# A change to a kernel

A Trainium2 kernel in Tile for eight cores. Each change is traced through the code before it is run; then its result is given, and at the end why.

## The inputs

From the reference program:

~~~python
D_MODEL = 1024
BATCH = 1
SEQ = 512
DEPTH = 1
N_HEADS = 8
HEAD_DIM = 64
N_KV = 2
GQA = N_HEADS // N_KV
CMP_BLOCK = 32
CMP_STRIDE = 16
SLC_BLOCK = 64
N_SLC = 16
WINDOW = 512
Q_BLOCK = 128
SLC_Q_BLOCK = 64
FORCE_SCORE = 1e4
SCALE = 1.0 / math.sqrt(HEAD_DIM)
CONV_WIDTH = D_MODEL
CONV_K = 3
D_FF = 4 * D_MODEL
EPS = 1e-6
NEG_INF = -1e30
QW = N_HEADS * HEAD_DIM
KVW = N_KV * HEAD_DIM
SPLITS = (QW, KVW, KVW, KVW, KVW, KVW, KVW, 3 * N_HEADS,
          CONV_WIDTH, CONV_WIDTH, CONV_WIDTH, D_MODEL, D_MODEL)
PROJ_WIDTH = sum(SPLITS)
SPLIT_POINTS = tuple(int(v) for v in np.cumsum(SPLITS)[:-1])
kernel_name = "hybrid_nsa_shortconv_gated_block"
_drawn_inputs = setup_float32
def setup_float32(seed: int = 0) -> dict:
    key = jax.random.key(0)
    ks = jax.random.split(key, 16)
    nrm = jax.random.normal
    L = DEPTH
    return {
        "x": nrm(ks[0], (BATCH, SEQ, D_MODEL), jnp.float32),
        "norm1_g": 1.0 + 0.1 * nrm(ks[1], (L, D_MODEL), jnp.float32),
        "w_in": nrm(ks[2], (L, D_MODEL, PROJ_WIDTH), jnp.float32) * D_MODEL ** -0.5,
        "q_norm_g": 1.0 + 0.1 * nrm(ks[3], (L, HEAD_DIM), jnp.float32),
        "k_norm_g": 1.0 + 0.1 * nrm(ks[4], (L, 3, HEAD_DIM), jnp.float32),
        "cmp_pos_k": 0.1 * nrm(ks[5], (L, CMP_BLOCK, HEAD_DIM), jnp.float32),
        "cmp_pos_v": 0.1 * nrm(ks[6], (L, CMP_BLOCK, HEAD_DIM), jnp.float32),
        "w_cmp_k": nrm(ks[7], (L, CMP_BLOCK * HEAD_DIM, HEAD_DIM), jnp.float32) * (CMP_BLOCK * HEAD_DIM) ** -0.5,
        "w_cmp_v": nrm(ks[8], (L, CMP_BLOCK * HEAD_DIM, HEAD_DIM), jnp.float32) * (CMP_BLOCK * HEAD_DIM) ** -0.5,
        "conv_w": nrm(ks[9], (L, CONV_K, CONV_WIDTH), jnp.float32) * CONV_K ** -0.5,
        "w_branch_a": nrm(ks[10], (L, QW, D_MODEL), jnp.float32) * QW ** -0.5,
        "w_branch_b": nrm(ks[11], (L, CONV_WIDTH, D_MODEL), jnp.float32) * CONV_WIDTH ** -0.5,
        "w_out": nrm(ks[12], (L, D_MODEL, D_MODEL), jnp.float32) * D_MODEL ** -0.5,
        "norm2_g": 1.0 + 0.1 * nrm(ks[13], (L, D_MODEL), jnp.float32),
        "w_up": nrm(ks[14], (L, D_MODEL, D_FF), jnp.float32) * D_MODEL ** -0.5,
        "w_down": nrm(ks[15], (L, D_FF, D_MODEL), jnp.float32) * D_FF ** -0.5,
    }
def setup_float32(seed=0):
    import zlib
    import numpy as np
    out = dict(_drawn_inputs(seed))
    spreads = {}
    factors = {'q_norm_g': 3.747, 'k_norm_g': 4.887, 'cmp_pos_k': 8.0}
    for name, (base, spread) in spreads.items():
        noise = np.random.default_rng([zlib.crc32(name.encode()), seed]).standard_normal(out[name].shape)
        drawn = base * np.exp(spread * noise) if base else spread * noise
        out[name] = __import__('jax').numpy.asarray(drawn.astype(out[name].dtype))
    for name, factor in factors.items():
        out[name] = (out[name] * factor).astype(out[name].dtype)
    return out
def setup_inputs():
    return {k: jnp.asarray(v).astype(jnp.bfloat16) for k, v in setup_float32(0).items()}
~~~

## The kernel

This version passes the check below. Parts that the changes do not touch are left out, as marked.

~~~python
import numpy as np
from concourse import bass, mybir
from concourse.kernels.custom_comms.operand import DstId, get_peer_info, remote_transfer
from concourse.masks import make_identity
from concourse.libnrt import PhysicalAddress, logical_to_physical_core_id
BF = mybir.dt.bfloat16
F = mybir.dt.float32
ALU = mybir.AluOpType
ACT = mybir.ActivationFunctionType
POOL = mybir.EngineType.Pool
EPS = 1e-6
NEG = -1e30
def input_shard_spec():
    quad = ("core_b", "hbm")
    return {
        "w_branch_a": (None, None, quad),
        "w_branch_b": (None, None, quad),
        "w_out": (None, None, quad),
        "w_up": (None, None, quad),
        "w_down": (None, quad, None),
    }
def rank_addr(arm, r):
    base = arm.logical - arm.logical % 8
    return PhysicalAddress.from_phys(logical_to_physical_core_id(base + r), node_id=arm.node_id_4)
def transfer(arm, r, src, dst, sem, mask=None):
    pa = rank_addr(arm, r)
    reach = get_peer_info(arm.pa, pa).peer_dma_mask
    return remote_transfer(
        dst_ids=[DstId(rid=pa.rid, pnc=pa.pnc)],
        dma_engine_mask=reach if mask is None else mask & reach,
        remote_sem=sem.sem,
        src=src,
        dst=dst,
    )
def a2a_masks(arm):
    masks = {}
    far = [r for r in range(8) if get_peer_info(arm.pa, rank_addr(arm, r)).peer_dma_mask != 0xFFFF]
    near = [r for r in range(8) if r not in far]
    reach = get_peer_info(arm.pa, rank_addr(arm, far[0])).peer_dma_mask
    fe = [e for e in range(16) if reach >> e & 1]
    ne = [e for e in range(16) if e not in fe]
    for n, r in enumerate(far):
        masks[r] = 1 << fe[2 * n] | 1 << fe[2 * n + 1]
    for n, r in enumerate(near):
        masks[r] = 1 << ne[2 * n] | 1 << ne[2 * n + 1]
    return masks
def consts():
    p = np.arange(128)[:, None]
    j = np.arange(512)[None, :] - 384
    d = np.where(j <= p, (j - p).astype(np.float64), NEG)
    t = 128 * np.arange(4)[None, :, None] + np.arange(128)[:, None, None]
    ce = 16 * np.arange(32)[None, None, :] + 31
    dc = np.where((t >= ce) & (ce < 512), -(t - ce).astype(np.float64), NEG).reshape(128, 128)
    slopes = np.broadcast_to(2.0 ** -(np.arange(8) + 1.0)[None, :], (128, 8))
    valid = (np.arange(128) >= 31).astype(np.float64)[:, None]
    return np.concatenate([d, dc, slopes, valid], axis=1).astype(np.float32)
def near_masks(arm, ranks):
    per = 16 // len(ranks)
    return {r: ((1 << per) - 1) << per * n for n, r in enumerate(ranks)}
def kernel(tc, ins, outs):
# ... lines 61 to 65 left out
    NCST = 512 + 128 + 8 + 1
# ... lines 67 to 72 left out
    ) as tf, tc.sbuf_pool(name="th", bufs=4) as th:
        with tc.manual_schedule():
            def T(shape, name, dt=BF, tag=None):
                return sb.tile(shape, dt, name=name, tag=tag or name)
            def TF(name):
                return tf.tile([128, 512], F, name=name, tag="f")
            def TH(name, shape=(128, 512)):
                return th.tile(list(shape), BF, name=name, tag="h")
            def bankS(name, shape=(128, 512), dt=F):
                return pss_.tile(list(shape), dt, name=name, tag="s")
            def bankT(name, shape=(128, 512), dt=F):
                return pst_.tile(list(shape), dt, name=name, tag="t")
            def fill(name, shape=(128, 512), dt=F):
                return psc_.tile(list(shape), dt, name=name, tag="c")
            def bankX(name, shape=(128, 512), dt=F):
                return psx_.tile(list(shape), dt, name=name, tag="x")
            def bankO(name, shape=(128, 512), dt=F):
                return pso_.tile(list(shape), dt, name=name, tag="o")
# ... lines 91 to 94 left out
            for _ in range(5):
                nc.tensor.matmul(warm[:], lhsT=ones[:, 0:128], rhs=ones[:], start=True, stop=True)
            def keep_warm(name, src, n):
                w = fill(name)
                p = src.shape[0]
                for _ in range(n):
                    nc.tensor.matmul(w[:, 0 : src.shape[1]], lhsT=ones[0:p, 0:128], rhs=src, start=True, stop=True)
            def rows(ap):
                return ap.rearrange("(k p) n -> p k n", p=128)
            def kvcols(p, b):
                return rows(w_in[:, bass.ds((p // 4) * 64 + (512 + 128 * b), 64)])
# ... lines 106 to 153 left out
            def load_wcv(b):
                nc.sync.dma_start(out=wcv[:, :, b, :], in_=rows(w_in[:, bass.ds((pid % 4) * 256 + (1304 + 1024 * b), 256)]))
# ... lines 156 to 166 left out
            wo = T([128, 8, 256], "wo")
            wu = T([128, 8, 1024], "wu")
            wd = T([128, 8, 4, 256], "wd")
            nc.sync.dma_start(out=wb[:], in_=rows(ins["w_branch_b"][0]))
            nc.sync.dma_start(out=wa[:], in_=rows(ins["w_branch_a"][0]))
            nc.sync.dma_start(out=wo[:], in_=rows(ins["w_out"][0]))
            def load_wu(k):
                nc.sync.dma_start(out=wu[:, k : k + 2, :], in_=rows(ins["w_up"][0][128 * k : 128 * k + 256, :]))
            load_wu(0)
            load_wu(2)
            u = T([128, 2, 258], "u")
            vc = T([32, 64], "vc")
            nc.gpsimd.memset(vc[:], 0.0)
            ZT = T([128, 4, 2, 256], "ZT")
            OT = T([128, 4, 256], "OT")
            MX = [T([128, 4, 2, 128], f"MX{c}") for c in range(2)]
            XP = [T([128, 4, 2, 128], f"XP{c}") for c in range(2)]
            DR = [[T([128, 256], f"DR{s}{h}") for h in range(2)] for s in range(4)]
            fin = [T([128, 2, 4, 256], f"fin{h}") for h in range(2)]
            coll = tc.collective(
                replica_groups=[list(range(8))],
                shared_outs=[ZT[:], OT[:], MX[0][:], MX[1][:], XP[0][:], XP[1][:], fin[0][:], fin[1][:]]
                + [DR[s][h][:] for s in (1, 2, 3) for h in range(2)],
                sems=15,
            )
            cc = coll.__enter__()
            semZ, semO, semM0, semM1, semX0, semX1, semF0, semF1, semL, *semD = cc.sems
            def send(transfers, src, block=False):
                engines = 0
                for t in transfers:
                    engines |= t.dma_engine_mask
                cc.remote_dma_fused(transfers, local_sem=semL)
                cc.wait_inc(semL, bin(engines).count("1"), acquire_for_writing=[src], block_collective=block)
            g1f = T([128, 8], "g1f", F)
            svf = T([128, 4], "svf", F)
            hf = T([128, 16], "hf", F)
            gT = bankX("gT", (128, 8), BF)
            nc.tensor.transpose(gT[:], gr[:], ident[0:8, 0:8])
            nc.vector.tensor_copy(g1f[:], gT[:])
            xg = T([128, 8, 514], "xg")
            nc.gpsimd.memset(xg[:, :, 0:2], 0.0)
            ssq = T([128, 4], "ssq", F)
            dump = T([128, 1024], "dump")
            ps_k, ps_q = bankS("ps_k"), bankS("ps_q")
            ps_kc = None
            def turn_x(t):
                xt = bankT(f"xt{t}", (128, 8, 128), BF)
                for k in range(8):
                    nc.tensor.transpose(xt[:, k, :], xn[:, t, 128 * k : 128 * k + 128], ident[:])
                nc.vector.tensor_tensor(xg[:, :, 2 + 128 * t : 130 + 128 * t], xt[:], g1f[:].unsqueeze(2).to_broadcast([128, 8, 128]), ALU.mult)
                nc.scalar.activation(dump[:], xn[:, t, :], ACT.Square, accum_out=ssq[:, t : t + 1])
            def proj(ps, w, t):
                for k in range(8):
                    nc.tensor.matmul(ps[:, 128 * t : 128 * t + 128], lhsT=w(k), rhs=xg[:, k, 2 + 128 * t : 130 + 128 * t], start=k == 0, stop=k == 7)
# ... lines 221 to 226 left out
            turn_x(3)
            nc.scalar.copy(wq[:, :, 1, :], wq[:, :, 0, :])
            proj(ps_k, wk_sw, 2)
            proj(ps_q, wq_2, 0)
            proj(ps_k, wk_sw, 3)
            nc.vector.tensor_copy(sr[:, 64:128], sr[:, 0:64])
            sv = bankO("sv", (128, 4), BF)
            nc.tensor.transpose(sv[:], sr[:], ident[0:4, 0:4])
            for t in range(1, 4):
                proj(ps_q, wq_2, t)
# ... lines 237 to 242 left out
            Dl = T([128, 4, 128], "Dl")
            nc.scalar.activation(lnr[:], ssq[:], ACT.Ln, bias=epsT[:], scale=1.0 / 1024)
            nc.scalar.activation(rT[:], lnr[:], ACT.Exp, scale=-0.5)
            nc.vector.tensor_scalar(xs[:], ssq[:], EPS, 1024 * EPS * EPS, ALU.mult, ALU.add)
            for t in range(4):
                nc.vector.tensor_scalar(De[:, t, :], ident[:], xs[:, t : t + 1], None, ALU.mult)
            nc.vector.tensor_scalar(rS[:], rT[:], 1024.0, None, ALU.mult)
            for t in range(4):
                nc.vector.tensor_scalar(Dh[:, t, :], ident[:], rS[:, t : t + 1], None, ALU.mult)
# ... lines 252 to 266 left out
            def norm_sum(pn, s2):
                nc.tensor.matmul(pn[:], lhsT=blk[:], rhs=s2[:], start=True, stop=False)
                nc.tensor.matmul(pn[:], lhsT=ones[:, 0:128], rhs=De[:].rearrange("p t q -> p (t q)"), start=False, stop=True)
            def kc_part(ks):
                for k in ks:
                    nc.tensor.matmul(ps_kc[:], lhsT=wk[:, k, 0:2, :], rhs=xg[:, k, 2:514], start=k == 0, stop=k == 7)
# ... lines 273 to 310 left out
            for i in range(4):
                Ps[i] = T([128, 2, 128 * (i + 1)], f"P{i}")
                nms[i] = T([128, 2], f"nm{i}", F)
            def qk(i, b):
                n = 128 * (i + 1)
                h = 64 * b
                psss[i, b] = bankS(f"pss{i}{b}")
                nc.tensor.matmul(
                    psss[i, b][:, 0:n], lhsT=qn[h : h + 64, 128 * i : 128 * i + 128], rhs=kn[h : h + 64, 0:n], start=True, stop=True
                )
            def smax(i, b):
                n = 128 * (i + 1)
                sss[i, b] = TF(f"ss{i}{b}")
                nc.vector.tensor_tensor_reduce(
                    out=sss[i, b][:, 0:n], in0=psss[i, b][:, 0:n], in1=Bm[:, 512 - n : 512], scale=-1.0, scalar=3e38,
                    op0=ALU.add, op1=ALU.min, accum_out=nms[i][:, b : b + 1],
                )
            def pexp(i, b):
                n = 128 * (i + 1)
                nc.scalar.activation(
                    Ps[i][:, b, :], sss[i, b][:, 0:n], ACT.Exp, bias=nms[i][:, b : b + 1], scale=-1.0, accum_out=la[:, b, i : i + 1]
                )
            psv = {}
            v = T([128, 4, 132], "v")
            def vproj(i):
                if i % 2 == 0:
                    psv[i // 2] = bankO(f"psv{i // 2}", (128, 2, 132))
                for k in range(8):
                    nc.tensor.matmul(
                        psv[i // 2][:, i % 2, 0:131], lhsT=xg[:, k, 2 + 128 * i : 130 + 128 * i], rhs=wv[:, k, 0:131], start=k == 0, stop=k == 7
                    )
            def vout(i):
                nc.scalar.activation(v[:, i, 0:131], psv[i // 2][:, i % 2, 0:131], ACT.Copy, scale=rT[:, i : i + 1])
            oT = T([64, 512], "oT")
# ... lines 345 to 348 left out
            ge = T([128, 3, 4], "ge", F)
            def turn(i):
                n = 128 * (i + 1)
                ptts[i] = bankT(f"ptt{i}", (128, 2 * n), BF)
                for j in range(2 * (i + 1)):
                    nc.tensor.transpose(
                        ptts[i][:, 128 * j : 128 * j + 128], Ps[i][:].rearrange("p b n -> p (b n)")[:, 128 * j : 128 * j + 128], ident[:]
                    )
                PTs[i] = T([128, 2 * n], f"PT{i}")
            def turn_v(i):
                n = 128 * (i + 1)
                nc.vector.tensor_copy(PTs[i][:, 0:n], ptts[i][:, 0:n])
            def turn_a(i):
                n = 128 * (i + 1)
                nc.scalar.copy(PTs[i][:, n:], ptts[i][:, n:])
            def pv(i):
                for b in range(2):
                    for kt in range(i + 1):
                        j = b * (i + 1) + kt
                        nc.tensor.matmul(
                            pso[:, i, 64 * b : 64 * b + 64], lhsT=PTs[i][:, 128 * j : 128 * j + 128], rhs=v[:, kt, 64 * b : 64 * b + 64],
                            start=kt == 0, stop=kt == i,
                        )
            def combine(*tiles):
                to = {}
                for i in tiles:
                    to[i] = T([128, 64], f"to{i}", F)
                    nc.vector.scalar_tensor_tensor(to[i][:], pso[:, i, 0:64], la[:, 0, i : i + 1], oc[:, i, :], ALU.mult, ALU.add)
                for i in tiles:
                    nc.vector.scalar_tensor_tensor(o_r[:, i, :], pso[:, i, 64:128], la[:, 1, i : i + 1], to[i][:], ALU.mult, ALU.add)
            def turn_o(i):
                otr = bankT(f"otr{i}", (64, 128), BF)
                nc.tensor.transpose(otr[:], o_r[:, i, :], ident[:])
                nc.scalar.copy(oT[:, 128 * i : 128 * i + 128], otr[:])
            dg = T([128, 2, 3, 128], "dg")
            c1 = TH("c1", (128, 2, 256))
            c1r = TH("c1r", (128, 2, 256))
            b0 = TH("b0", (128, 2, 256))
            bb = T([128, 2, 256], "bb")
            ch = T([128, 2, 2], "ch", F)
            zT = T([128, 2, 256], "zT")
            pcv = {}
            def conv(b, ct):
                if ct == 0:
                    pcv[b] = fill(f"pscv{b}", (128, 2, 256))
                for k in range(8):
                    nc.tensor.matmul(pcv[b][:, ct, :], lhsT=wcv[:, k, b, 128 * ct : 128 * ct + 128], rhs=xo[:, k, 2:258], start=k == 0, stop=k == 7)
            def conv_halo(out, b):
                for ct in range(2):
                    for k in range(8):
                        nc.tensor.matmul(out[:, ct, :], lhsT=wcv[:, k, b, 128 * ct : 128 * ct + 128], rhs=xo[:, k, 0:2], start=k == 0, stop=k == 7)
            lo4, hi4 = range(4), range(4, 8)
            pcs = T([128, 1], "pcs", F)
            kc1 = T([128, 32], "kc1")
            kc2 = T([64, 32], "kc2")
            kcl = T([64, 32], "kcl", F)
            kcr = T([64, 32], "kcr", F)
            kcn = T([64, 32], "kcn")
            sc = T([128, 4, 32], "sc", F)
            Pc = T([128, 4, 32], "Pc")
            mc = T([128, 4], "mc", F)
            lc = T([128, 4], "lc", F)
            PTc = T([32, 512], "PTc")
            AX = mybir.AxisListType.X
            xo = T([128, 8, 258], "xo")
            row0g = (pidg // 4) * 256
            nc.gpsimd.tensor_copy(xo[:], xg[:, :, bass.ds(row0g, 258)])
            qk(3, 0)
            qk(3, 1)
            nc.gpsimd.tensor_copy(rBo[:], rB[:, bass.ds(row0g, 256)])
            nc.gpsimd.tensor_copy(r2o[:], r2[:, bass.ds(row0g, 258)])
            for ct in range(2):
                for t in range(3):
                    nc.gpsimd.tensor_scalar(dg[:, ct, t, :], ident[:], hf[:, 8 + 4 * ct + t : 9 + 4 * ct + t], None, ALU.mult)
            smax(3, 0)
            nc.vector.tensor_tensor(kcv[:, 0:512], ps_kc[:], rB[:], ALU.mult)
            vproj(0)
            pexp(3, 0)
            qk(2, 0)
            smax(3, 1)
            vproj(1)
            vout(0)
            pexp(3, 1)
            smax(2, 0)
            qk(2, 1)
            psc = bankX("psc", (128, 33))
            for l in range(32):
                nc.tensor.matmul(psc[:], lhsT=wcmp[:, l, :], rhs=kcv[:, l : l + 513 : 16], start=l == 0, stop=l == 31)
            conv(1, 0)
            vout(1)
            smax(2, 1)
            pexp(2, 0)
            pexp(2, 1)
            turn(3)
            nc.vector.tensor_copy(pcs[:], psc[:, 32:33])
            nc.vector.tensor_scalar(kc1[:], psc[:, 0:32], pcs[:], None, ALU.add)
            nc.vector.tensor_tensor(kc2[:], kc1[0:64, :], kc1[0:64, :], ALU.mult)
            turn_v(3)
            turn_a(3)
            qk(1, 0)
            qk(1, 1)
            smax(1, 0)
            pkc = bankX("pkc", (64, 32))
            nc.tensor.matmul(pkc[:], lhsT=blk[0:64, 0:64], rhs=kc2[:], start=True, stop=True)
            nc.scalar.activation(kcl[:], pkc[:], ACT.Ln, bias=epsT[0:64, :])
            nc.scalar.activation(kcr[:], kcl[:], ACT.Exp, scale=-0.5)
            conv(1, 1)
            pvc = bankX("pvc", (32, 128), BF)
            nc.tensor.transpose(pvc[:], kc1[:], ident[:])
            smax(1, 1)
            nc.vector.scalar_tensor_tensor(kcn[:], kc1[0:64, :], svf[0:64, 2:3], kcr[:], ALU.mult, ALU.mult)
            nc.vector.tensor_copy(vc[0:31, :], pvc[0:31, 64:128])
            pexp(1, 0)
            pexp(1, 1)
            nc.scalar.copy(c1[:], pcv[1][:])
            turn(2)
            qk(0, 0)
            qk(0, 1)
            turn_v(2)
            turn_a(2)
            pch = bankX("pch", (128, 136))
            pcc = pch[:, 0:128].rearrange("p (i c) -> p i c", c=32)
            halo = [pch[:, 128 + 4 * n : 132 + 4 * n].rearrange("p (c r) -> p c r", r=2) for n in range(2)]
            conv_halo(halo[0], 1)
            conv_halo(halo[1], 2)
            for i in range(4):
                nc.tensor.matmul(pcc[:, i, :], lhsT=qn[0:64, 128 * i : 128 * i + 128], rhs=kcn[:], start=True, stop=True)
            smax(0, 0)
            smax(0, 1)
            nc.gpsimd.tensor_tensor(c1r[:], c1[:], r2o[:, 2:258].unsqueeze(1).to_broadcast([128, 2, 256]), ALU.mult)
            conv(0, 0)
            nc.vector.tensor_tensor(sc[:], pcc, Bc[:], ALU.add)
            nc.vector.tensor_tensor(ch[:], halo[0], r2o[:, 0:2].unsqueeze(1).to_broadcast([128, 2, 2]), ALU.mult)
            nc.vector.tensor_tensor(u[:, :, 0:2], halo[1], ch[:], ALU.mult)
            nc.vector.tensor_reduce(mc[:], sc[:], AX, ALU.max)
            nc.vector.tensor_tensor(sc[:], sc[:], mc[:].unsqueeze(2).to_broadcast([128, 4, 32]), ALU.subtract)
            pexp(0, 0)
            pexp(0, 1)
            nc.scalar.activation(Pc[:], sc[:], ACT.Exp)
            conv(0, 1)
            nc.scalar.copy(b0[:], pcv[0][:])
            nc.gpsimd.tensor_tensor(bb[:], b0[:], rBo[:].unsqueeze(1).to_broadcast([128, 2, 256]), ALU.mult)
            vproj(2)
            vproj(3)
            vout(2)
            vout(3)
            turn(1)
            turn_v(1)
            turn_a(1)
            nc.scalar.activation(ge[:].rearrange("p b i -> p i b"), v[:, :, 128:131], ACT.Exp, scale=-1.0)
            turn(0)
            turn_v(0)
            turn_a(0)
            ptc = bankX("ptc", (32, 512), BF)
            for i in range(4):
                nc.tensor.transpose(ptc[:, 128 * i : 128 * i + 128], Pc[:, i, :], ident[:])
            nc.scalar.copy(PTc[:], ptc[:])
            conv(2, 0)
            conv(2, 1)
            nc.vector.tensor_reduce(lc[:], Pc[:], AX, ALU.add)
            nc.vector.reciprocal(lc[:], lc[:])
            nc.vector.reciprocal(la[:], la[:])
            nc.vector.tensor_scalar(
                gs[:], ge[:], 1.0, None, ALU.add
            )
            nc.vector.reciprocal(gs[:], gs[:])
            nc.vector.tensor_tensor(gs[:, 0, 0:1], gs[:, 0, 0:1], cst[:, 648:649], ALU.mult)
            nc.vector.scalar_tensor_tensor(la[:], la[:], 1e30, gs[:, 1:3, :], ALU.min, ALU.mult)
            nc.vector.scalar_tensor_tensor(lc[:], lc[:], 1e30, gs[:, 0, :], ALU.min, ALU.mult)
            nc.vector.tensor_tensor(u[:, :, 2:258], pcv[2][:], c1r[:], ALU.mult)
            sg, psg, gt = {}, {}, {}
            def gate(b, ct, ks):
                if ct == 0 and ks[0] == 0:
                    psg[b] = bankS(f"psg{b}", (128, 2, 256))
                for k in ks:
                    nc.tensor.matmul(psg[b][:, ct, :], lhsT=wg[:, b, k, 128 * ct : 128 * ct + 128], rhs=xo[:, k, 2:258], start=k == 0, stop=k == 7)
            def gate_out(b):
                gt[b] = TH(f"gt{b}", (128, 2, 256))
                nc.vector.tensor_tensor(gt[b][:], psg[b][:], rBo[:].unsqueeze(1).to_broadcast([128, 2, 256]), ALU.mult)
                sg[b] = T([128, 2, 256], f"sg{b}")
                nc.scalar.activation(sg[b][:], gt[b][:], ACT.Sigmoid, bias=zero[:])
            pso = bankO("pso", (128, 4, 128))
            pv(3)
            pco = bankX("pco", (128, 4, 64))
            for i in range(4):
                nc.tensor.matmul(pco[:, i, :], lhsT=PTc[:, 128 * i : 128 * i + 128], rhs=vc[:], start=True, stop=True)
            for i in (2, 1, 0):
                pv(i)
            psy = fill("psy", (128, 2, 256))
            for ct in range(2):
                for t in range(3):
                    nc.tensor.matmul(psy[:, ct, :], lhsT=dg[:, ct, t, :], rhs=u[:, ct, t : t + 256], start=t == 0, stop=t == 2)
            nc.vector.tensor_tensor(oc[:], pco[:], lc[:].unsqueeze(2).to_broadcast([128, 4, 64]), ALU.mult)
            combine(3, 2)
            nc.vector.tensor_tensor(zT[:], psy[:], bb[:], ALU.mult)
            combine(1, 0)
            gate(1, 0, lo4)
            turn_o(3)
            turn_o(2)
            gate(1, 0, hi4)
            turn_o(1)
            turn_o(0)
            gate(1, 1, range(8))
            qv = pidv % 4
            xTq = T([128, 2, 2, 128], "xTq")
            xnq = T([128, 2, 256], "xnq")
            nc.vector.tensor_copy(xnq[:], xn[:, bass.ds((pidv // 4) * 2, 2), bass.ds(qv * 256, 256)])
            zero = T([128, 1], "zero", F)
            nc.gpsimd.tensor_scalar(zero[:], la[:, 0, 0:1], 0.0, None, ALU.mult)
            gate_out(1)
            gate(0, 0, range(8))
            gate(0, 1, range(8))
            for k in range(4):
                nc.vector.tensor_scalar(wu[:, k, :], wu[:, k, :], hf[:, k : k + 1], None, ALU.mult)
            gate_out(0)
            xtq = bankX("xtq", (128, 2, 2, 128), BF)
            for t in range(2):
                for ct in range(2):
                    nc.tensor.transpose(xtq[:, t, ct, :], xnq[:, t, 128 * ct : 128 * ct + 128], ident[:])
            nc.vector.tensor_copy(xTq[:], xtq[:])
            def gather(src, dst, sem):
                for arm in tc.SwitchCoreId([POOL], n=128):
                    me = arm.logical % 8
                    quad = [me - me % 4 + s for s in range(4)]
                    masks = near_masks(arm, quad)
                    send([transfer(arm, r, src, dst[:, me % 4], sem, masks[r]) for r in quad], src)
            gather(zT[:], ZT, semZ)
            for arm in tc.SwitchCoreId([POOL], n=128):
                me = arm.logical % 8
                masks = a2a_masks(arm)
                h = 64 * (me % 2)
                send(
                    [transfer(arm, r, oT[:, 256 * (r // 4) : 256 * (r // 4) + 256], OT[h : h + 64, me // 2, :], semO, masks[r]) for r in range(8)],
                    oT[:],
                )
            nc.gpsimd.tensor_copy(wu[0:1, 4:7:2, 0], zT[0:1, 0, 0:2])
            nc.gpsimd.tensor_copy(wd[0:1, 0, :, 0], zT[0:1, 0, 0:4])
            cc.wait_inc(semZ, 16, acquire=[ZT[:]])
            cc.wait_inc(semO, 16, acquire=[OT[:]])
            qs = pid % 4
            flip = {0: qs, 1: (pid + 1 + 2 * (pid % 2)) % 4, 2: (pid + 2) % 4, 3: (3 + 3 * qs) % 4}
            def load_wd(h):
                for s in range(4):
                    nc.sync.dma_start(
                        out=wd[:, h : h + 4, s, :], in_=rows(ins["w_down"][0][128 * h : 128 * h + 512, bass.ds(flip[s] * 256, 256)])
                    )
            load_wu(4)
            load_wu(6)
            load_wd(0)
            ma = T([128, 2, 2, 128], "ma")
            mb = T([128, 2, 2, 128], "mb")
            mxs = T([128, 2, 2, 128], "mxs")
            psB, psA = {}, {}
            def branch_b(t):
                psB[t] = bankT(f"psB{t}", (128, 2, 128))
                for ct in range(2):
                    for k in range(8):
                        nc.tensor.matmul(
                            psB[t][:, ct, :], lhsT=wb[:, k, 128 * ct : 128 * ct + 128], rhs=ZT[:, k // 2, k % 2, 128 * t : 128 * t + 128],
                            start=k == 0, stop=k == 7,
                        )
                nc.vector.tensor_tensor(mb[:, t], psB[t][:], sg[1][:, :, 128 * t : 128 * t + 128], ALU.mult)
            def branch_a(t):
                psA[t] = bankS(f"psA{t}", (128, 2, 128))
                for ct in range(2):
                    for k in range(4):
                        nc.tensor.matmul(
                            psA[t][:, ct, :], lhsT=wa[:, k, 128 * ct : 128 * ct + 128], rhs=OT[:, k, 128 * t : 128 * t + 128],
                            start=k == 0, stop=k == 3,
                        )
                nc.vector.tensor_tensor(ma[:, t], psA[t][:], sg[0][:, :, 128 * t : 128 * t + 128], ALU.mult)
                nc.vector.tensor_tensor(mxs[:, t], ma[:, t], mb[:, t], ALU.add)
                gather(mxs[:, t], MX[t], (semM0, semM1)[t])
            branch_b(0)
            branch_a(0)
            branch_b(1)
            branch_a(1)
            for t in range(2):
                cc.wait_inc((semM0, semM1)[t], 16, acquire=[MX[t][:]])
            keep_warm("warm2", ones[:], 6)
            for k in range(4, 8):
                nc.vector.tensor_scalar(wu[:, k, :], wu[:, k, :], hf[:, k : k + 1], None, ALU.mult)
            xq = T([128, 2, 2, 128], "xq")
            for t in range(2):
                psY = (fill, bankX)[t](f"psY{t}", (128, 2, 128))
                for ct in range(2):
                    for m in range(4):
                        for ci in range(2):
                            nc.tensor.matmul(
                                psY[:, ct, :], lhsT=wo[:, 2 * m + ci, 128 * ct : 128 * ct + 128], rhs=MX[t][:, m, ci, :],
                                start=m == 0 and ci == 0, stop=m == 3 and ci == 1,
                            )
                nc.vector.tensor_tensor(xq[:, t], psY[:], xTq[:, t], ALU.add)
                gather(xq[:, t], XP[t], (semX0, semX1)[t])
            nc.gpsimd.tensor_copy(wd[0:1, 4, :, 0], xq[0:1, 1, 0, 0:4])
            load_wd(4)
            for t in range(2):
                cc.wait_inc((semX0, semX1)[t], 16, acquire=[XP[t][:]])
            keep_warm("warm3", ones[:], 4)
            hid = T([128, 2, 8, 128], "hid")
            sq2 = T([128, 2, 4, 2, 128], "sq2")
            rr = T([128, 2], "rr", F)
            def up(t, f):
                psU = (bankT, bankS)[t](f"psU{t}{f}", (128, 4, 128))
                for c4 in range(4):
                    ft = 4 * f + c4
                    for k in range(8):
                        nc.tensor.matmul(
                            psU[:, c4, :], lhsT=wu[:, k, 128 * ft : 128 * ft + 128], rhs=XP[t][:, k // 2, k % 2, :], start=k == 0, stop=k == 7
                        )
                rl = TH(f"rl{t}{f}", (128, 4, 128))
                nc.scalar.activation(rl[:], psU[:], ACT.Relu)
                nc.vector.tensor_tensor(hid[:, t, 4 * f : 4 * f + 4, :], rl[:], rl[:], ALU.mult)
            def row_scale(t):
                psR = bankX(f"psR{t}", (128, 1))
                for k in range(8):
                    nc.tensor.matmul(psR[:], lhsT=sq2[:, t, k // 2, k % 2, :], rhs=ones[:, 0:1], start=k == 0, stop=k == 7)
                nc.vector.tensor_scalar(rr[:, t : t + 1], psR[:], EPS, None, ALU.add)
                nc.vector.reciprocal(rr[:, t : t + 1], rr[:, t : t + 1])
            banks = [bankS, bankT, fill]
            count = [0]
            def down(t, s):
                psD = banks[count[0] % 3](f"psD{t}{s}", (128, 256))
                count[0] += 1
                for ft in range(8):
                    nc.tensor.matmul(psD[:], lhsT=hid[:, t, ft, :], rhs=wd[:, ft, s, :], start=ft == 0, stop=ft == 7)
                return psD
            def down_send(t, s):
                psD = down(t, s)
                dsd = T([128, 256], f"dsd{t}{s}")
                nc.scalar.activation(dsd[:], psD[:], ACT.Copy, scale=rr[:, t : t + 1])
                for arm in tc.SwitchCoreId([POOL], n=128):
                    me = arm.logical % 8
                    send([transfer(arm, me ^ s, dsd[:], DR[s][t][:], semD[3 * t + 3 - s])], dsd[:])
            fo = T([128, 2, 256], "fo")
            def reduce_in(t, s):
                cc.wait_inc(semD[3 * t + 3 - s], 16, acquire=[DR[s][t][:]])
                nc.vector.tensor_tensor(xr[:, t, :], xr[:, t, :], DR[s][t][:], ALU.add)
            def finish(t, psD0):
                nc.vector.scalar_tensor_tensor(fo[:, t, :], psD0[:], rr[:, t : t + 1], xr[:, t, :], ALU.mult, ALU.add)
                for arm in tc.SwitchCoreId([POOL], n=128):
                    me = arm.logical % 8
                    reach = get_peer_info(arm.pa, rank_addr(arm, 0)).peer_dma_mask
                    eng = [e for e in range(16) if reach >> e & 1][:8]
                    send([transfer(arm, 0, fo[:, t, :], fin[t][:, me // 4, me % 4, :], (semF0, semF1)[t], sum(1 << e for e in eng))], fo[:, t, :], block=t == 1)
# ... lines 694 to 720 left out
            for arm in tc.SwitchCoreId([POOL, mybir.EngineType.SP], n=128):
                if arm.logical % 8 == 0:
                    for t in range(2):
                        cc.wait_inc((semF0, semF1)[t], 64, acquire=[fin[t][:]])
                        for g in range(2):
                            r0 = 256 * g + 128 * t
# ... lines 727 to 729 left out
~~~

## The check

Each version is built for the chip and then run in the instruction-level simulator with its race detector on. The run must end, and the outputs must be finite and agree with the reference within bounds. A version can fail by a data race, a semaphore race, a deadlock, NaN or inf, wrong values, a read of memory that it has not written, or a refusal by the build. The simulator fills memory that was never written with NaN and refuses most reads of bytes that still belong to an earlier tile. Tile gives a tile its slot at its first write; tiles of one tag take their slots in the order in which the code first writes them, while other ready work may be reordered; a deadlock over slots is found when the kernel is built.

## Change 1, to the kernel above

~~~diff
--- before.py
+++ after.py
@@ -206,7 +206,7 @@
             xg = T([128, 8, 514], "xg")
             nc.gpsimd.memset(xg[:, :, 0:2], 0.0)
             ssq = T([128, 4], "ssq", F)
-            dump = T([128, 1024], "dump")
+            dump = tf.tile([128, 1024], BF, name="dump", tag="f")
             ps_k, ps_q = bankS("ps_k"), bankS("ps_q")
             ps_kc = None
             def turn_x(t):
@@ -388,16 +388,16 @@
             ch = T([128, 2, 2], "ch", F)
             zT = T([128, 2, 256], "zT")
             pcv = {}
-            def conv(b, ct):
-                if ct == 0:
-                    pcv[b] = fill(f"pscv{b}", (128, 2, 256))
-                for k in range(8):
+            def conv(b, ct, ks):
+                if ct == 0 and ks[0] == 0:
+                    pcv[b] = (bankS, fill, bankS)[b](f"pscv{b}", (128, 2, 256))
+                for k in ks:
                     nc.tensor.matmul(pcv[b][:, ct, :], lhsT=wcv[:, k, b, 128 * ct : 128 * ct + 128], rhs=xo[:, k, 2:258], start=k == 0, stop=k == 7)
             def conv_halo(out, b):
                 for ct in range(2):
                     for k in range(8):
                         nc.tensor.matmul(out[:, ct, :], lhsT=wcv[:, k, b, 128 * ct : 128 * ct + 128], rhs=xo[:, k, 0:2], start=k == 0, stop=k == 7)
-            lo4, hi4 = range(4), range(4, 8)
+            lo4, hi4, all8 = range(4), range(4, 8), range(8)
             pcs = T([128, 1], "pcs", F)
             kc1 = T([128, 32], "kc1")
             kc2 = T([64, 32], "kc2")
@@ -431,148 +431,100 @@
             pexp(3, 1)
             smax(2, 0)
             qk(2, 1)
+            vout(1)
+            smax(2, 1)
             psc = bankX("psc", (128, 33))
             for l in range(32):
                 nc.tensor.matmul(psc[:], lhsT=wcmp[:, l, :], rhs=kcv[:, l : l + 513 : 16], start=l == 0, stop=l == 31)
-            conv(1, 0)
-            vout(1)
-            smax(2, 1)
             pexp(2, 0)
-            pexp(2, 1)
-            turn(3)
+            qk(1, 0)
+            qk(1, 1)
             nc.vector.tensor_copy(pcs[:], psc[:, 32:33])
             nc.vector.tensor_scalar(kc1[:], psc[:, 0:32], pcs[:], None, ALU.add)
             nc.vector.tensor_tensor(kc2[:], kc1[0:64, :], kc1[0:64, :], ALU.mult)
-            turn_v(3)
-            turn_a(3)
-            qk(1, 0)
-            qk(1, 1)
+            turn(3)
             smax(1, 0)
             pkc = bankX("pkc", (64, 32))
             nc.tensor.matmul(pkc[:], lhsT=blk[0:64, 0:64], rhs=kc2[:], start=True, stop=True)
             nc.scalar.activation(kcl[:], pkc[:], ACT.Ln, bias=epsT[0:64, :])
             nc.scalar.activation(kcr[:], kcl[:], ACT.Exp, scale=-0.5)
-            conv(1, 1)
+            smax(1, 1)
+            pexp(2, 1)
+            turn_v(3)
+            turn_a(3)
+            qk(0, 0)
+            vproj(2)
             pvc = bankX("pvc", (32, 128), BF)
             nc.tensor.transpose(pvc[:], kc1[:], ident[:])
-            smax(1, 1)
             nc.vector.scalar_tensor_tensor(kcn[:], kc1[0:64, :], svf[0:64, 2:3], kcr[:], ALU.mult, ALU.mult)
             nc.vector.tensor_copy(vc[0:31, :], pvc[0:31, 64:128])
             pexp(1, 0)
             pexp(1, 1)
-            nc.scalar.copy(c1[:], pcv[1][:])
-            turn(2)
-            qk(0, 0)
             qk(0, 1)
-            turn_v(2)
-            turn_a(2)
-            pch = bankX("pch", (128, 136))
-            pcc = pch[:, 0:128].rearrange("p (i c) -> p i c", c=32)
-            halo = [pch[:, 128 + 4 * n : 132 + 4 * n].rearrange("p (c r) -> p c r", r=2) for n in range(2)]
-            conv_halo(halo[0], 1)
-            conv_halo(halo[1], 2)
+            pcc = bankX("pcc", (128, 4, 32))
             for i in range(4):
                 nc.tensor.matmul(pcc[:, i, :], lhsT=qn[0:64, 128 * i : 128 * i + 128], rhs=kcn[:], start=True, stop=True)
+            turn(2)
             smax(0, 0)
             smax(0, 1)
-            nc.gpsimd.tensor_tensor(c1r[:], c1[:], r2o[:, 2:258].unsqueeze(1).to_broadcast([128, 2, 256]), ALU.mult)
-            conv(0, 0)
-            nc.vector.tensor_tensor(sc[:], pcc, Bc[:], ALU.add)
-            nc.vector.tensor_tensor(ch[:], halo[0], r2o[:, 0:2].unsqueeze(1).to_broadcast([128, 2, 2]), ALU.mult)
-            nc.vector.tensor_tensor(u[:, :, 0:2], halo[1], ch[:], ALU.mult)
+            vproj(3)
+            nc.vector.tensor_tensor(sc[:], pcc[:], Bc[:], ALU.add)
             nc.vector.tensor_reduce(mc[:], sc[:], AX, ALU.max)
+            turn_v(2)
             nc.vector.tensor_tensor(sc[:], sc[:], mc[:].unsqueeze(2).to_broadcast([128, 4, 32]), ALU.subtract)
             pexp(0, 0)
             pexp(0, 1)
             nc.scalar.activation(Pc[:], sc[:], ACT.Exp)
-            conv(0, 1)
-            nc.scalar.copy(b0[:], pcv[0][:])
-            nc.gpsimd.tensor_tensor(bb[:], b0[:], rBo[:].unsqueeze(1).to_broadcast([128, 2, 256]), ALU.mult)
-            vproj(2)
-            vproj(3)
+            turn_a(2)
             vout(2)
             vout(3)
             turn(1)
             turn_v(1)
             turn_a(1)
+            conv(1, 0, lo4)
             nc.scalar.activation(ge[:].rearrange("p b i -> p i b"), v[:, :, 128:131], ACT.Exp, scale=-1.0)
-            turn(0)
-            turn_v(0)
-            turn_a(0)
             ptc = bankX("ptc", (32, 512), BF)
             for i in range(4):
                 nc.tensor.transpose(ptc[:, 128 * i : 128 * i + 128], Pc[:, i, :], ident[:])
             nc.scalar.copy(PTc[:], ptc[:])
-            conv(2, 0)
-            conv(2, 1)
+            turn(0)
+            turn_v(0)
+            turn_a(0)
             nc.vector.tensor_reduce(lc[:], Pc[:], AX, ALU.add)
             nc.vector.reciprocal(lc[:], lc[:])
             nc.vector.reciprocal(la[:], la[:])
-            nc.vector.tensor_scalar(
-                gs[:], ge[:], 1.0, None, ALU.add
-            )
+            nc.vector.tensor_scalar(gs[:], ge[:], 1.0, None, ALU.add)
             nc.vector.reciprocal(gs[:], gs[:])
             nc.vector.tensor_tensor(gs[:, 0, 0:1], gs[:, 0, 0:1], cst[:, 648:649], ALU.mult)
             nc.vector.scalar_tensor_tensor(la[:], la[:], 1e30, gs[:, 1:3, :], ALU.min, ALU.mult)
             nc.vector.scalar_tensor_tensor(lc[:], lc[:], 1e30, gs[:, 0, :], ALU.min, ALU.mult)
-            nc.vector.tensor_tensor(u[:, :, 2:258], pcv[2][:], c1r[:], ALU.mult)
-            sg, psg, gt = {}, {}, {}
-            def gate(b, ct, ks):
-                if ct == 0 and ks[0] == 0:
-                    psg[b] = bankS(f"psg{b}", (128, 2, 256))
-                for k in ks:
-                    nc.tensor.matmul(psg[b][:, ct, :], lhsT=wg[:, b, k, 128 * ct : 128 * ct + 128], rhs=xo[:, k, 2:258], start=k == 0, stop=k == 7)
-            def gate_out(b):
-                gt[b] = TH(f"gt{b}", (128, 2, 256))
-                nc.vector.tensor_tensor(gt[b][:], psg[b][:], rBo[:].unsqueeze(1).to_broadcast([128, 2, 256]), ALU.mult)
-                sg[b] = T([128, 2, 256], f"sg{b}")
-                nc.scalar.activation(sg[b][:], gt[b][:], ACT.Sigmoid, bias=zero[:])
             pso = bankO("pso", (128, 4, 128))
             pv(3)
+            pv(2)
             pco = bankX("pco", (128, 4, 64))
             for i in range(4):
                 nc.tensor.matmul(pco[:, i, :], lhsT=PTc[:, 128 * i : 128 * i + 128], rhs=vc[:], start=True, stop=True)
-            for i in (2, 1, 0):
-                pv(i)
-            psy = fill("psy", (128, 2, 256))
-            for ct in range(2):
-                for t in range(3):
-                    nc.tensor.matmul(psy[:, ct, :], lhsT=dg[:, ct, t, :], rhs=u[:, ct, t : t + 256], start=t == 0, stop=t == 2)
+            pv(1)
+            pv(0)
             nc.vector.tensor_tensor(oc[:], pco[:], lc[:].unsqueeze(2).to_broadcast([128, 4, 64]), ALU.mult)
+            conv(1, 0, hi4)
             combine(3, 2)
-            nc.vector.tensor_tensor(zT[:], psy[:], bb[:], ALU.mult)
-            combine(1, 0)
-            gate(1, 0, lo4)
+            conv(1, 1, lo4)
             turn_o(3)
             turn_o(2)
-            gate(1, 0, hi4)
+            combine(1, 0)
+            conv(1, 1, hi4)
             turn_o(1)
             turn_o(0)
-            gate(1, 1, range(8))
-            qv = pidv % 4
-            xTq = T([128, 2, 2, 128], "xTq")
-            xnq = T([128, 2, 256], "xnq")
-            nc.vector.tensor_copy(xnq[:], xn[:, bass.ds((pidv // 4) * 2, 2), bass.ds(qv * 256, 256)])
+            nc.scalar.copy(c1[:], pcv[1][:])
             zero = T([128, 1], "zero", F)
             nc.gpsimd.tensor_scalar(zero[:], la[:, 0, 0:1], 0.0, None, ALU.mult)
-            gate_out(1)
-            gate(0, 0, range(8))
-            gate(0, 1, range(8))
-            for k in range(4):
-                nc.vector.tensor_scalar(wu[:, k, :], wu[:, k, :], hf[:, k : k + 1], None, ALU.mult)
-            gate_out(0)
-            xtq = bankX("xtq", (128, 2, 2, 128), BF)
-            for t in range(2):
-                for ct in range(2):
-                    nc.tensor.transpose(xtq[:, t, ct, :], xnq[:, t, 128 * ct : 128 * ct + 128], ident[:])
-            nc.vector.tensor_copy(xTq[:], xtq[:])
             def gather(src, dst, sem):
                 for arm in tc.SwitchCoreId([POOL], n=128):
                     me = arm.logical % 8
                     quad = [me - me % 4 + s for s in range(4)]
                     masks = near_masks(arm, quad)
                     send([transfer(arm, r, src, dst[:, me % 4], sem, masks[r]) for r in quad], src)
-            gather(zT[:], ZT, semZ)
             for arm in tc.SwitchCoreId([POOL], n=128):
                 me = arm.logical % 8
                 masks = a2a_masks(arm)
@@ -581,10 +533,62 @@
                     [transfer(arm, r, oT[:, 256 * (r // 4) : 256 * (r // 4) + 256], OT[h : h + 64, me // 2, :], semO, masks[r]) for r in range(8)],
                     oT[:],
                 )
-            nc.gpsimd.tensor_copy(wu[0:1, 4:7:2, 0], zT[0:1, 0, 0:2])
+            nc.gpsimd.tensor_copy(wu[0:1, 4:7:2, 0], oT[0:1, 0:2])
+            load_wu(4)
+            load_wu(6)
+            sg, psg, gt = {}, {}, {}
+            def gate(b, t):
+                psg[b, t] = bankS(f"psg{b}{t}", (128, 2, 128))
+                for ct in range(2):
+                    for k in range(8):
+                        nc.tensor.matmul(
+                            psg[b, t][:, ct, :], lhsT=wg[:, b, k, 128 * ct : 128 * ct + 128], rhs=xo[:, k, 2 + 128 * t : 130 + 128 * t],
+                            start=k == 0, stop=k == 7,
+                        )
+            def gate_out(b, t):
+                gt[b, t] = TH(f"gt{b}{t}", (128, 2, 128))
+                nc.vector.tensor_tensor(
+                    gt[b, t][:], psg[b, t][:], rBo[:, 128 * t : 128 * t + 128].unsqueeze(1).to_broadcast([128, 2, 128]), ALU.mult
+                )
+                sg[b, t] = T([128, 2, 128], f"sg{b}{t}")
+                nc.scalar.activation(sg[b, t][:], gt[b, t][:], ACT.Sigmoid, bias=zero[:])
+            conv(0, 0, all8)
+            nc.gpsimd.tensor_tensor(c1r[:], c1[:], r2o[:, 2:258].unsqueeze(1).to_broadcast([128, 2, 256]), ALU.mult)
+            conv(0, 1, all8)
+            nc.scalar.copy(b0[:], pcv[0][:])
+            nc.gpsimd.tensor_tensor(bb[:], b0[:], rBo[:].unsqueeze(1).to_broadcast([128, 2, 256]), ALU.mult)
+            halo = bankX("halo", (128, 2, 2, 2))
+            conv_halo(halo[:, 0], 1)
+            conv_halo(halo[:, 1], 2)
+            nc.vector.tensor_tensor(ch[:], halo[:, 0], r2o[:, 0:2].unsqueeze(1).to_broadcast([128, 2, 2]), ALU.mult)
+            nc.vector.tensor_tensor(u[:, :, 0:2], halo[:, 1], ch[:], ALU.mult)
+            conv(2, 0, all8)
+            conv(2, 1, all8)
+            nc.vector.tensor_tensor(u[:, :, 2:258], pcv[2][:], c1r[:], ALU.mult)
+            qv = pidv % 4
+            xTq = T([128, 2, 2, 128], "xTq")
+            xnq = T([128, 2, 256], "xnq")
+            nc.vector.tensor_copy(xnq[:], xn[:, bass.ds((pidv // 4) * 2, 2), bass.ds(qv * 256, 256)])
+            gate(1, 0)
+            gate_out(1, 0)
+            psy = fill("psy", (128, 2, 256))
+            for ct in range(2):
+                for t in range(3):
+                    nc.tensor.matmul(psy[:, ct, :], lhsT=dg[:, ct, t, :], rhs=u[:, ct, t : t + 256], start=t == 0, stop=t == 2)
+            nc.vector.tensor_tensor(zT[:], psy[:], bb[:], ALU.mult)
+            gather(zT[:], ZT, semZ)
             nc.gpsimd.tensor_copy(wd[0:1, 0, :, 0], zT[0:1, 0, 0:4])
+            gate(0, 0)
+            gate_out(0, 0)
+            xtq = bankX("xtq", (128, 2, 2, 128), BF)
+            for t in range(2):
+                for ct in range(2):
+                    nc.tensor.transpose(xtq[:, t, ct, :], xnq[:, t, 128 * ct : 128 * ct + 128], ident[:])
+            for k in range(2):
+                nc.vector.tensor_scalar(wu[:, k, :], wu[:, k, :], hf[:, k : k + 1], None, ALU.mult)
+            nc.vector.tensor_copy(xTq[:], xtq[:])
+            cc.wait_inc(semO, 16, acquire=[OT[:]])
             cc.wait_inc(semZ, 16, acquire=[ZT[:]])
-            cc.wait_inc(semO, 16, acquire=[OT[:]])
             qs = pid % 4
             flip = {0: qs, 1: (pid + 1 + 2 * (pid % 2)) % 4, 2: (pid + 2) % 4, 3: (3 + 3 * qs) % 4}
             def load_wd(h):
@@ -592,8 +596,6 @@
                     nc.sync.dma_start(
                         out=wd[:, h : h + 4, s, :], in_=rows(ins["w_down"][0][128 * h : 128 * h + 512, bass.ds(flip[s] * 256, 256)])
                     )
-            load_wu(4)
-            load_wu(6)
             load_wd(0)
             ma = T([128, 2, 2, 128], "ma")
             mb = T([128, 2, 2, 128], "mb")
@@ -607,30 +609,40 @@
                             psB[t][:, ct, :], lhsT=wb[:, k, 128 * ct : 128 * ct + 128], rhs=ZT[:, k // 2, k % 2, 128 * t : 128 * t + 128],
                             start=k == 0, stop=k == 7,
                         )
-                nc.vector.tensor_tensor(mb[:, t], psB[t][:], sg[1][:, :, 128 * t : 128 * t + 128], ALU.mult)
             def branch_a(t):
-                psA[t] = bankS(f"psA{t}", (128, 2, 128))
+                psA[t] = (bankO, fill)[t](f"psA{t}", (128, 2, 128))
                 for ct in range(2):
                     for k in range(4):
                         nc.tensor.matmul(
                             psA[t][:, ct, :], lhsT=wa[:, k, 128 * ct : 128 * ct + 128], rhs=OT[:, k, 128 * t : 128 * t + 128],
                             start=k == 0, stop=k == 3,
                         )
-                nc.vector.tensor_tensor(ma[:, t], psA[t][:], sg[0][:, :, 128 * t : 128 * t + 128], ALU.mult)
+            def mix_a(t):
+                nc.vector.tensor_tensor(ma[:, t], psA[t][:], sg[0, t][:], ALU.mult)
+            def mix_b(t):
+                nc.vector.tensor_tensor(mb[:, t], psB[t][:], sg[1, t][:], ALU.mult)
                 nc.vector.tensor_tensor(mxs[:, t], ma[:, t], mb[:, t], ALU.add)
                 gather(mxs[:, t], MX[t], (semM0, semM1)[t])
+            branch_a(0)
+            mix_a(0)
+            gate(1, 1)
+            gate_out(1, 1)
+            branch_a(1)
             branch_b(0)
-            branch_a(0)
+            mix_b(0)
+            gate(0, 1)
+            gate_out(0, 1)
             branch_b(1)
-            branch_a(1)
+            mix_a(1)
+            mix_b(1)
             for t in range(2):
                 cc.wait_inc((semM0, semM1)[t], 16, acquire=[MX[t][:]])
-            keep_warm("warm2", ones[:], 6)
-            for k in range(4, 8):
+            keep_warm("warm2", ones[:], 3)
+            for k in range(2, 6):
                 nc.vector.tensor_scalar(wu[:, k, :], wu[:, k, :], hf[:, k : k + 1], None, ALU.mult)
             xq = T([128, 2, 2, 128], "xq")
             for t in range(2):
-                psY = (fill, bankX)[t](f"psY{t}", (128, 2, 128))
+                psY = (bankX, bankO)[t](f"psY{t}", (128, 2, 128))
                 for ct in range(2):
                     for m in range(4):
                         for ci in range(2):
@@ -640,11 +652,12 @@
                             )
                 nc.vector.tensor_tensor(xq[:, t], psY[:], xTq[:, t], ALU.add)
                 gather(xq[:, t], XP[t], (semX0, semX1)[t])
+                nc.vector.tensor_scalar(wu[:, 6 + t, :], wu[:, 6 + t, :], hf[:, 6 + t : 7 + t], None, ALU.mult)
             nc.gpsimd.tensor_copy(wd[0:1, 4, :, 0], xq[0:1, 1, 0, 0:4])
             load_wd(4)
             for t in range(2):
                 cc.wait_inc((semX0, semX1)[t], 16, acquire=[XP[t][:]])
-            keep_warm("warm3", ones[:], 4)
+            keep_warm("warm3", ones[:], 2)
             hid = T([128, 2, 8, 128], "hid")
             sq2 = T([128, 2, 4, 2, 128], "sq2")
             rr = T([128, 2], "rr", F)
~~~

### Trace

1. The hunks, in order.
 - `dump` moves from its own tag to pool `tf`, tag `"f"`.
 - `conv` takes `ks`. `pcv[0]` and `pcv[2]` go to `bankS`, `pcv[1]` stays on `fill`. `all8` is added.
 - The attention section is reordered: `vproj(2)`, `qk(1,*)`, `qk(0,*)` and `turn(2)` move, and `pch` becomes `pcc` and a later `halo`.
 - The `oT` send comes before the `zT` gather. `wu[0:1, 4:7:2, 0]` is now copied from `oT`, with `load_wu(4)` and `load_wu(6)` behind it.
 - `gate` and `gate_out` split by `t`, giving `psg[b, t]`, `gt[b, t]` and `sg[b, t]`. Convs 0 and 2, `u`, `psy` and `zT` come after the `oT` send.
 - The waits on `semO` and `semZ` swap.
 - Branches split into `branch_a`, `branch_b`, `mix_a`, `mix_b`. `psA` goes to `bankO`/`fill`, `psY` to `bankX`/`bankO`.
 - `wu` scaling is spread differently, and the warm counts fall.

2. `dump` is 1024 bf16 = 2048 B; a `TF` tile is 512 fp32 = 2048 B, so the tag's slot size does not grow. It is written only by the four Squares in the printed `turn_x` and never read there. Could it hold a slot that an `ss` tile needs? Its last printed writer is `turn_x(3)`, well ahead of `smax(3, 0)` and dependent on nothing after it. Any `TF` tile in the left-out lines is unseen. On the printed lines the slot comes back.

3. Slots of tag `"f"` later, taken at a strict two. `smax(1, 0)` needs `ss20`, freed by `pexp(2, 0)`, which stands before `kcl` on ScalarE. `smax(1, 1)` needs `ss21`, freed by `pexp(2, 1)`, which now stands behind `kcl` and `kcr`. Does `kcl` wait on `smax(1, 1)`? `kcl` needs `pkc`, which needs `kc2`, written on VectorE before `smax(1, 0)`. On TensorE `pkc` stands behind `turn(3)`, needing `pexp(3, 1)`, and behind `qk(1, 1)`, needing at most `smax(2, 1)`. None leads back to `smax(1, 1)`. `smax(0, 0)` and `smax(0, 1)` need `pexp(1, 0)` and `pexp(1, 1)`, behind `turn_a(3)`. No cycle.

4. `bankS` order: `pss30, 31, 20, 21, 10, 11, 00, 01, pscv0, pscv2, psg10, psg00, psg11, psg01`. Two slots, by hand: `pss10` waits for `smax(2, 0)`; `pss00` for `smax(1, 0)`, which needs `psc` ahead of it through `kc1`, and `psc` precedes on TensorE. `pss01` waits for `smax(1, 1)`, closed above. `pscv0` waits for `smax(0, 0)`; `pscv2` for `smax(0, 1)`. `psg10` waits for the copy to `b0`, `psg00` for the multiply into `u`, `psg11` for `gate_out(1, 0)`, `psg01` for `gate_out(0, 0)`. Each reader is coded before the tile that needs its slot.

5. `bankX` with one slot: `psc, pkc, pvc, pcc, ptc, pco, halo, xtq, psY0`. `pvc` waits for `kcl`; `pcc` for the copy into `vc`, which on VectorE follows `turn_v(3)` and `kcn`, both fed from earlier TensorE work. `ptc` waits for the add into `sc`, behind `smax(0, 1)` fed by `qk(0, 1)`. `pco` waits for `PTc`, `halo` for `oc`, `xtq` for the write of `u[:, :, 0:2]`, `psY0` for `xTq`. All are earlier in code.

6. `bankO`: `psv0, psv1, pso, psA0, psY1`. The early `vproj(2)` needs `psv0` freed by `vout(0)` and `vout(1)`; `vout(1)` is now before `psc`, with `vproj(1)` before it. `pso` needs `vout(2)` and `vout(3)`, whose matmuls precede. `psA0` needs the `combine` reads. `fill`: `pscv1` is freed by `c1`, then `psy` by `zT`, `psA1` by `mix_a(1)`, then `warm2`. `bankT`: `ptt1` needs at worst `turn_a(2)`, which sits behind `Pc`; `Pc` needs the subtract after `turn_v(2)`, and `turn(2)` is earlier on TensorE. Closed.

7. Is the split conv sum kept intact? `conv(1, 0, lo4)` starts at k=0 and `hi4` ends at k=7; between them come `ptc`, `ptt0`, `pso` and `pco`, all tiles of other pools. The Trainium skill (PSUM) says a starting matmul clears the written-bits of its whole bank over the quadrants it writes. Column half `ct=1` starts only after `ct=0` has stopped, so clearing bits harms no open sum, and data stays. `halo` works likewise: four groups of eight matmuls, each closed before the next. `halo[:, 0]` is [128, 2, 2], matching `ch`.

8. Tag `"h"`, four slots: `c1, c1r, b0, gt10, gt00, gt11, gt01, rl...`. At worst, `gt00` needs `c1` freed by the Pool multiply, `gt11` needs `c1r` freed by `u`, `gt01` needs `b0` freed by `bb`. Pool's order is `zero`, the `oT` send, the `wu` copy, `c1r`, `bb`, the `zT` gather. Could the send's wait on `semL` stop `c1r` for ever? It counts 16 local engine completions, and nothing of `c1r` feeds them. Closed.

9. Remote counts. In the `oT` send each of eight ranks gets two engines: 16 on `semL` and, from eight senders, 16 on `semO`. `zT`: four ranks by four engines, 16 and 16. The two landing semaphores are distinct, so swapping their waits mixes nothing. Each `send` still carries its own `semL` wait before the next. Every core sends both before waiting on either.

10. Data ahead of each read. The `oT` send follows all four `turn_o`, and `combine(1, 0)` precedes `turn_o(1)`. `u[:, :, 0:2]` and `u[:, :, 2:258]` both precede `psy`; `bb` precedes `zT`. `ge` reads `v` columns 128:131 after `vout(3)`. `la` is inverted after `pexp(0, 1)`. `sg[0, 0]` and `sg[1, 0]` exist before `mix_a(0)` and `mix_b(0)`; `sg[1, 1]` and `sg[0, 1]` before `mix_a(1)` and `mix_b(1)`. `zero` precedes every sigmoid. Gate columns for t=1 are `xo` 130:258, matching `rBo` 128:256.

11. `wu`: the copy has [1, 2] on both sides, on GpSimd, SBUF to SBUF, and the loads of k 4..7 overwrite it; Tile orders them by the shared bytes. Scaling: k 0, 1 early; 2..5 after the `MX` waits; 6 and 7 in the `psY` loop. Each slice is scaled exactly once, after its load and before `up`. `load_wd(0)` keeps its `zT` copy in front.

12. Engine rules: no GpSimd operand is in PSUM (`c1r`, `bb` and `zero` read SBUF); each new VectorE multiply has at most one PSUM input; `psg` takes 1 KiB of a 2 KiB bank. The four `sg` tiles take as many bytes as the two removed, and `dump` gives its separate 2 KiB back.

13. Weighing. No fault follows from the printed lines. The riskiest change is the early slot use, `smax(1, 1)` behind `pexp(2, 1)` behind `kcl`; it is closed by `kc2` being written before `smax(1, 0)`. What remains open is the pool sizes and unseen uses of `dump` or tag `"f"`. The forecast is a pass.

Verdict before the run: it passes the check (chance of passing: 84 in 100).

### Result

The version passed the check.

## Why change 1 passed

A near version was refused by the build:

~~~text
ValueError: Not enough space for pool "th" with 4 kb per partition, max_allocated=0 in MemoryType.SB. There was 2.9375 kb per partition left
Pool allocated at kernel.py:92
~~~

From that version to this one:

~~~diff
--- before.py
+++ after.py
@@ -207,5 +207,5 @@
             nc.gpsimd.memset(xg[:, :, 0:2], 0.0)
             ssq = T([128, 4], "ssq", F)
-            dump = T([128, 1024], "dump")
+            dump = tf.tile([128, 1024], BF, name="dump", tag="f")
             ps_k, ps_q = bankS("ps_k"), bankS("ps_q")
             ps_kc = None
@@ -547,5 +547,5 @@
                         )
             def gate_out(b, t):
-                gt[b, t] = T([128, 2, 128], f"gt{b}{t}")
+                gt[b, t] = TH(f"gt{b}{t}", (128, 2, 128))
                 nc.vector.tensor_tensor(
                     gt[b, t][:], psg[b, t][:], rBo[:, 128 * t : 128 * t + 128].unsqueeze(1).to_broadcast([128, 2, 128]), ALU.mult
~~~

SBUF space was the tightest place. The rule, from the code and Tile's tag sharing: `T` gives each name its own tag and so its own bytes, while tiles of one tag share that pool's slots, sized to the largest.

The near version kept `dump = T([128, 1024], "dump")`, 2048 B per partition, and gave each of the four `gt{b}{t}` a tile through `T`: 2·128·2 = 512 B each, 2048 B together. Its message says that pool "th" needs 4 kb and that 2.9375 kb were left. Four `"h"` slots of 128×512 bf16, 1024 B each, make that 4 kb. The shortfall is 1.0625 KiB.

This version writes `dump = tf.tile([128, 1024], BF, name="dump", tag="f")`. A `TF` tile is 512·4 = 2048 B, so the slot does not grow. It also writes `gt[b, t] = TH(...)`, 512 B inside a 1024 B slot. Together they free 4 KiB: 6.9375 KiB before "th", 2.9375 KiB after it. By this sum either edit alone leaves 4.9375 KiB and would fit (not run).

Sharing is safe in order as well: the last printed write of `dump` is in `turn_x(3)`, ahead of `smax(3, 0)`, and the readers of `c1`, `c1r` and `b0` are coded before the `gt` tile that reuses each slot.

On a chip. No chip run of this version is shown, and a pass in the simulator leaves that open.

The trace in hindsight. The forecast was right. Steps 2 and 12 decided it for space (2048 B against a 2048 B slot, 2 KiB given back), with step 8 putting `gt` on tag `"h"`. The weighing ranked the `smax(1, 1)` slot chain first and left pool sizes open; the near run shows space was the close margin.

Step 9 is false in "Each `send` still carries its own `semL` wait before the next": `block=False` there, so `cc.wait_inc` only declares a count. It holds no engine and no later send; later writes of `src` wait. The question in step 8 supposes the same hold: the `semL` count does not keep the multiply into `c1r` waiting.

Steps 3 to 6 rested on slot counts in left-out lines ("strict two", "one slot"). The result settles their doubts about build-time deadlock and the doubt about unseen uses of tag `"f"`.

To carry over. When a change splits tiles or adds names in a nearly full SBUF, add bytes per partition for each new own-tag tile, and check that a tile moved to a shared tag neither enlarges the slot nor outlives its reuse.
